# Layer-1 projection weights split ahead of time into a DRAM stash during the layer-0 MLP, then reloaded as ready hi/lo tiles

A Trainium2 kernel in Tile, reviewed for correctness before it was run.

## The reference

~~~python
import jax, jax.numpy as jnp
from jax import lax
import numpy as np
D_MODEL = 1024
BATCH = 1
SEQ = 512
DEPTH = 2
N_META = 16
MIX_WIDTH = D_MODEL
ATTN_WIDTH = MIX_WIDTH // 2
CONV_WIDTH = MIX_WIDTH - ATTN_WIDTH
HEAD_DIM = 64
N_Q_HEADS = ATTN_WIDTH // HEAD_DIM
N_KV_HEADS = 2
GROUP = N_Q_HEADS // N_KV_HEADS
KV_WIDTH = N_KV_HEADS * HEAD_DIM
CONV_GROUPS = 8
CONV_K = 3
WINDOW = 128
BLOCK = 128
LEAD_PAD = BLOCK - N_META
ROPE_THETA = 500000.0
ROT_DIM = HEAD_DIM // 4
D_FF = 4 * D_MODEL
IN_WIDTH = ATTN_WIDTH + 2 * KV_WIDTH + 3 * CONV_WIDTH
EPS = 1e-6
kernel_name = 'hymba_swa_sink_shortconv_sandwich'
def rmsnorm(x, g):
    x32 = x.astype(jnp.float32)
    y = x32 * lax.rsqrt(jnp.mean(x32 * x32, axis=-1, keepdims=True) + EPS)
    return y.astype(x.dtype) * g.astype(x.dtype)
def rope_tables(n_pos):
    pos = jnp.arange(n_pos, dtype=jnp.float32)
    inv_freq = jnp.power(jnp.float32(ROPE_THETA), -jnp.arange(0, ROT_DIM, 2, dtype=jnp.float32) / ROT_DIM)
    ang = pos[:, None] * inv_freq[None, :]
    return jnp.cos(ang), jnp.sin(ang)
def partial_rope(t, cos, sin):
    half = ROT_DIM // 2
    t32 = t[..., :ROT_DIM].astype(jnp.float32)
    t1, t2 = t32[..., :half], t32[..., half:]
    c, s = cos[None, :, None, :], sin[None, :, None, :]
    rot = jnp.concatenate([t1 * c - t2 * s, t2 * c + t1 * s], axis=-1).astype(t.dtype)
    return jnp.concatenate([rot, t[..., ROT_DIM:]], axis=-1)
def sliding_window_gqa_sinks(q, k, v, sink):
    bsz, L = q.shape[0], q.shape[1]
    pad = ((0, 0), (LEAD_PAD, 0), (0, 0), (0, 0))
    q, k, v = jnp.pad(q, pad), jnp.pad(k, pad), jnp.pad(v, pad)
    Lp = L + LEAD_PAD
    nb = Lp // BLOCK
    qb = q.reshape(bsz, nb, BLOCK, N_KV_HEADS, GROUP, HEAD_DIM)
    def band(t):
        tb = t.reshape(bsz, nb, BLOCK, N_KV_HEADS, HEAD_DIM)
        prev = jnp.pad(tb, ((0, 0), (1, 0), (0, 0), (0, 0), (0, 0)))[:, :-1]
        return jnp.concatenate([prev, tb], axis=2)
    kw, vw = band(k), band(v)
    s = jnp.einsum('bnqhgd,bnkhd->bnhgqk', qb, kw,
                   preferred_element_type=jnp.float32) * (HEAD_DIM ** -0.5)
    blk = jnp.arange(nb)[:, None, None]
    qpos = blk * BLOCK + jnp.arange(BLOCK)[None, :, None]
    kpos = (blk - 1) * BLOCK + jnp.arange(2 * BLOCK)[None, None, :]
    mask = (kpos <= qpos) & (qpos - kpos < WINDOW) & (kpos >= LEAD_PAD)
    s = jnp.where(mask[None, :, None, None], s, -jnp.inf)
    sk = sink.astype(jnp.float32).reshape(1, 1, N_KV_HEADS, GROUP, 1, 1)
    m = jnp.maximum(jnp.max(s, axis=-1, keepdims=True), sk)
    e = jnp.exp(s - m)
    p = e / (jnp.sum(e, axis=-1, keepdims=True) + jnp.exp(sk - m))
    o = jnp.einsum('bnhgqk,bnkhd->bnqhgd', p.astype(v.dtype), vw)
    return o.reshape(bsz, Lp, N_Q_HEADS * HEAD_DIM)[:, LEAD_PAD:]
def short_gated_conv(b_gate, c_gate, h, w):
    u = c_gate * h
    y = lax.conv_general_dilated(u, w[:, None, :].astype(u.dtype), window_strides=(1,),
                                 padding=[(CONV_K - 1, 0)],
                                 dimension_numbers=('NWC', 'WIO', 'NWC'),
                                 feature_group_count=CONV_WIDTH)
    return b_gate * y
def setup_inputs(seed: int = 0) -> dict:
    key = jax.random.key(seed)
    ks = jax.random.split(key, 16)
    f32 = jnp.float32
    def nrm(k, shape, scale):
        return jax.random.normal(k, shape, f32) * scale
    def gain(k, shape):
        return 1.0 + 0.05 * jax.random.normal(k, shape, f32)
    return {
        'x': nrm(ks[0], (BATCH, SEQ, D_MODEL), 1.0),
        'meta_tokens': nrm(ks[1], (N_META, D_MODEL), 1.0),
        'mix_pre_g': gain(ks[2], (DEPTH, D_MODEL)),
        'w_in': nrm(ks[3], (DEPTH, D_MODEL, IN_WIDTH), D_MODEL ** -0.5),
        'conv_w': nrm(ks[4], (DEPTH, CONV_K, CONV_WIDTH), CONV_K ** -0.5),
        'sinks': nrm(ks[5], (DEPTH, N_Q_HEADS), 0.5),
        'attn_out_g': gain(ks[6], (DEPTH, ATTN_WIDTH)),
        'conv_out_g': gain(ks[7], (DEPTH, CONV_WIDTH)),
        'w_out': nrm(ks[8], (DEPTH, MIX_WIDTH, D_MODEL), MIX_WIDTH ** -0.5),
        'mix_post_g': gain(ks[9], (DEPTH, D_MODEL)),
        'mlp_pre_g': gain(ks[10], (DEPTH, D_MODEL)),
        'w_up': nrm(ks[11], (DEPTH, D_MODEL, D_FF), D_MODEL ** -0.5),
        'w_down': nrm(ks[12], (DEPTH, D_FF, D_MODEL), D_FF ** -0.5),
        'mlp_post_g': gain(ks[13], (DEPTH, D_MODEL)),
    }
def reference(x, meta_tokens, mix_pre_g, w_in, conv_w, sinks, attn_out_g, conv_out_g,
              w_out, mix_post_g, mlp_pre_g, w_up, w_down, mlp_post_g):
    bsz = x.shape[0]
    meta = jnp.broadcast_to(meta_tokens[None].astype(x.dtype), (bsz, N_META, D_MODEL))
    h = jnp.concatenate([meta, x], axis=1)
    L = h.shape[1]
    cos, sin = rope_tables(L)
    s_q = ATTN_WIDTH
    s_k = s_q + KV_WIDTH
    s_v = s_k + KV_WIDTH
    s_b = s_v + CONV_WIDTH
    s_c = s_b + CONV_WIDTH
    for l in range(DEPTH):
        a = rmsnorm(h, mix_pre_g[l])
        proj = a @ w_in[l]
        q = proj[..., :s_q].reshape(bsz, L, N_Q_HEADS, HEAD_DIM)
        k = proj[..., s_q:s_k].reshape(bsz, L, N_KV_HEADS, HEAD_DIM)
        v = proj[..., s_k:s_v].reshape(bsz, L, N_KV_HEADS, HEAD_DIM)
        b_gate = proj[..., s_v:s_b]
        c_gate = proj[..., s_b:s_c]
        hc = proj[..., s_c:]
        q = partial_rope(q, cos, sin)
        k = partial_rope(k, cos, sin)
        y_attn = sliding_window_gqa_sinks(q, k, v, sinks[l])
        y_conv = short_gated_conv(b_gate, c_gate, hc, conv_w[l])
        y = jnp.concatenate([rmsnorm(y_attn, attn_out_g[l]),
                             rmsnorm(y_conv, conv_out_g[l])], axis=-1)
        h = h + rmsnorm(y @ w_out[l], mix_post_g[l])
        a = rmsnorm(h, mlp_pre_g[l])
        f = jnp.square(jax.nn.relu(a @ w_up[l])) @ w_down[l]
        h = h + rmsnorm(f, mlp_post_g[l])
    return h[:, N_META:]
_drawn_inputs = setup_inputs
def setup_inputs(seed=0):
    import zlib
    import numpy as np
    out = dict(_drawn_inputs(seed))
    spreads = {}
    factors = {'sinks': 8.0}
    for name, (base, spread) in spreads.items():
        noise = np.random.default_rng([zlib.crc32(name.encode()), seed]).standard_normal(out[name].shape)
        drawn = base * np.exp(spread * noise) if base else spread * noise
        out[name] = __import__('jax').numpy.asarray(drawn.astype(out[name].dtype))
    for name, factor in factors.items():
        out[name] = (out[name] * factor).astype(out[name].dtype)
    return out
~~~

## The kernel before

This version passed the check below.

~~~python
from contextlib import ExitStack
import numpy as np
import concourse.bass as bass
from concourse import mybir
from concourse._compat import with_exitstack
F32 = mybir.dt.float32
F32R = mybir.dt.float32r
AF = mybir.ActivationFunctionType
ALU = mybir.AluOpType
P = 128
D = 1024
KT = D // P
NM = 16
L = 528
LP = 640
PAD = 112
NCH = 4
CAP, PCAP = 7, 5
NA = 5
SCORES_AT = 4
PERIODS = (2, 2, 2, 2, 2, 2, 2, 2)
AHEAD = 3
EPS = 1e-6
NEG = -1.0e30
RA = (0, 272)
RB = (272, 528)
XA = (16, 272)
G_PRE, G_ATT, G_CONV, G_POST, G_MPRE, G_MPOST, G_CW, G_N = 0, 8, 12, 16, 24, 32, 40, 52
@with_exitstack
def trunk_kernel(ctx, tc, xT, gains, sinkb, sinkm, rope, masks, maskm, ident_in, w_in, w_out, w_up, w_down, outT):
    nc = tc.nc
    ACT, DVE, POOL, PE = nc.scalar, nc.vector, nc.gpsimd, nc.tensor
    ACT.preload_act_table_set("natural_log_exp_and_others")
    cp = ctx.enter_context(tc.tile_pool(name="cp", bufs=1))
    wp = ctx.enter_context(tc.tile_pool(name="wp", bufs=1))
    tp = ctx.enter_context(tc.tile_pool(name="tp", bufs=1))
    pp = ctx.enter_context(tc.tile_pool(name="pp", bufs=8, space=bass.MemoryType.PSUM))
    def bank():
        return pp.tile([P, 512], F32, tag="ps", name="ps")
    def tmp(w=272):
        return tp.tile([P, 272], F32, tag="t", name="t", bufs=8)[:, :w]
    h = cp.tile([P, KT, L], F32, name="h")
    z = cp.tile([P, KT, L], F32, name="z")
    a_hi = cp.tile([P, KT, L], F32R, name="a_hi")
    a_lo = cp.tile([P, KT, L], F32R, name="a_lo")
    f_hi = cp.tile([P, KT, L], F32R, name="f_hi")
    f_lo = cp.tile([P, KT, L], F32R, name="f_lo")
    kk = cp.tile([P, 2, LP], F32R, name="kk")
    k_hi, k_lo = kk[:, 0, :], kk[:, 1, :]
    vv = cp.tile([P, 5, 2, P], F32R, name="vv")
    gt = cp.tile([P, 2, G_N], F32, name="gt")
    sb = cp.tile([P, 2, 8], F32, name="sb")
    sm = cp.tile([64, 2, 2], F32, name="sm")
    rt = cp.tile([P, L], F32, name="rt")
    ct, st, r2, sws = z[:, 4, :], z[:, 5, :], z[:, 7, :], (z[:, 6, :], z[:, 3, :], z[:, 2, :])
    qm = cp.tile([P, 2, 64], F32R, name="qm")
    tx = cp.tile([P, 4, L // 2], F32R, name="tx0")
    mk = cp.tile([P, 256], F32, name="mk")
    mkm = cp.tile([64, NM], F32, name="mkm")
    ident = cp.tile([P, P], F32, name="ident")
    ones = cp.tile([P, 2, P], F32, name="ones")
    epst = cp.tile([P, 4], F32, name="epst")
    blocks = []
    for l in range(2):
        blocks += [("in", l, 512), ("in", l, 640)]
        blocks += [("q", l, j) for j in range(4)]
        for jp in range(2):
            for base in (1280, 1792, 768):
                blocks += [("in", l, base + 256 * jp + 128 * m) for m in range(2)]
        blocks += [("out", l, m) for m in range(8)]
        for c in range(NCH):
            if c:
                blocks += [("upx", l, (8 * c + 2 * m, n)) for m in range(4) for n in range(7)]
            else:
                blocks += [("up", l, 8 * c + m) for m in range(8)]
            blocks += [("down", l, (c, m)) for m in range(8)]
    size = lambda i: 1 if blocks[i][0] == "upx" else 2
    prepared = []
    last_load = []
    used = [0]
    done = [0]
    taken = [0]
    cap = [CAP]
    def half():
        return wp.tile([P, 4, P], F32, tag="wraw", name="wraw", bufs=5)
    def cast(raw, hi, lo):
        ACT.activation(hi, raw, AF.Copy)
        DVE.tensor_tensor(lo, raw, hi.bitcast(F32), ALU.subtract)
    pair = {}
    def prep_pair(l, m, n):
        if n == 0:
            for name, k, mm in (("A11", 0, m), ("A21", 0, m + 1), ("A22", 4, m + 1), ("A12", 4, m)):
                pair[name] = half()
                nc.sync.dma_start(pair[name], w_up[l].rearrange("(k p) m -> p k m", p=P)[:, k:k + 4, P * mm:P * mm + P])
        flat = lambda t: t.rearrange("p k m -> p (k m)")
        f = wp.tile([P, KT, P], F32R, tag="w", name="wf", bufs=2 * CAP)
        if n == 1:
            pair["S1"], pair["S2"] = (utile()[:, :512].rearrange("p (k m) -> p k m", k=4) for _ in range(2))
            DVE.tensor_tensor(pair["S1"], pair["A21"], pair["A22"], ALU.add)
            DVE.tensor_tensor(pair["S2"], pair["A11"], pair["S1"], ALU.subtract)
        if n == 2:
            pair["S3"] = pair["A21"]
            DVE.tensor_tensor(pair["S3"], pair["A21"], pair["A11"], ALU.subtract)
        if n == 6:
            pair["S4"] = pair["S2"]
            DVE.tensor_tensor(pair["S4"], pair["A12"], pair["S2"], ALU.add)
        cast(pair[("A11", "S2", "S3", "S1", "A12", "A22", "S4")[n]], f[:, 0:4, :], f[:, 4:8, :])
        prepared.append((f[:, 0:4, :], f[:, 4:8, :]))
    def prep(beside=None):
        if len(prepared) == len(blocks):
            return
        taken[0] += size(len(prepared))
        kind, l, sub = blocks[len(prepared)]
        if kind == "upx":
            return prep_pair(l, *sub)
        hi = wp.tile([P, KT, P], F32R, tag="w", name="whi", bufs=2 * CAP)
        lo = wp.tile([P, KT, P], F32R, tag="w", name="wlo", bufs=2 * CAP)
        raws = []
        for i in range(2):
            raw = half()
            raws.append(raw)
            ks = slice(4 * i, 4 * i + 4)
            dma = nc.sync.dma_start
            if kind == "out":
                col = slice(P * sub, P * sub + P)
                if i == 0:
                    for g in range(2):
                        dma(raw[g * 64:(g + 1) * 64], w_out[l, g * 256:(g + 1) * 256, col].rearrange("(j p) m -> p j m", p=64))
                else:
                    dma(raw, w_out[l, 512:1024, col].rearrange("(k p) m -> p k m", p=P))
            elif kind == "q":
                for g in range(2):
                    last_load[:] = [dma(raw[:, :, 64 * g:64 * g + 64], w_in[l].rearrange("(k p) m -> p k m", p=P)[
                        :, ks, 256 * g + 64 * sub:256 * g + 64 * sub + 64])]
            elif kind == "down":
                c, m = sub
                dma(raw, w_down[l, c * 1024:(c + 1) * 1024, P * m:P * m + P].rearrange("(k p) m -> p k m", p=P)[:, ks, :])
            else:
                src, off = (w_in, sub) if kind == "in" else (w_up, P * sub)
                last_load[:] = [dma(raw, src[l].rearrange("(k p) m -> p k m", p=P)[:, ks, off:off + P])]
            if beside:
                beside[2 * i]()
                cast(raw, hi[:, ks, :], lo[:, ks, :])
                beside[2 * i + 1]()
        if not beside:
            for i in range(2):
                ks = slice(4 * i, 4 * i + 4)
                cast(raws[i], hi[:, ks, :], lo[:, ks, :])
        prepared.append((hi, lo))
    def wtile():
        used[0] += 1
        return used[0] - 1
    def wtiles(n):
        return [wtile() for _ in range(n)]
    def refill(most=9):
        while len(prepared) < len(blocks) and taken[0] + size(len(prepared)) <= 2 * cap[0] and most:
            prep()
            most -= 1
    def tile_done(most=9):
        taken[0] -= size(done[0])
        done[0] += 1
        refill(most)
    def mm3(ps, whi, wlo, ahi, alo, first, last, onto=False):
        PE.matmul(ps, whi, ahi, start=first, stop=False, skip_group_check=onto)
        PE.matmul(ps, whi, alo, start=False, stop=False, skip_group_check=onto)
        PE.matmul(ps, wlo, ahi, start=False, stop=last, skip_group_check=onto)
    def mm2(ps, a, b, first, last):
        for n in range(2):
            PE.matmul(ps, a[n], b[n], start=first and n == 0, stop=last and n == 1)
    def mms(items, act, hooks={}):
        banks = [bank() for _ in items]
        items = [(prepared[w], r, ev) for w, r, ev in items]
        for k in range(KT):
            ahi, alo = act(k)
            for (w, (t0, t1), _), ps in zip(items, banks):
                mm3(ps[:, :t1 - t0], w[0][:, k, :], w[1][:, k, :], ahi[:, t0:t1], alo[:, t0:t1], k == 0, k == KT - 1)
            if k in hooks:
                hooks[k]()
        return [lambda ev=ev, ps=ps, n=t1 - t0: ev(ps[:, :n]) for (_, (t0, t1), ev), ps in zip(items, banks)]
    def gemm(item, act):
        for ev in mms([item], act):
            ev()
    def act_a(k):
        return a_hi[:, k, :], a_lo[:, k, :]
    def act_f(k):
        return f_hi[:, k, :], f_lo[:, k, :]
    def act_y(k):
        s = k + 4 if k < 4 else k - 4
        return f_hi[:, s, :], f_lo[:, s, :]
    def meansq(acc, which, more=None):
        n = acc.shape[1]
        ps = bank()[:, :n]
        PE.matmul(ps, ones[:, which, :], acc, start=True, stop=more is None)
        if more is not None:
            PE.matmul(ps, ones[:, which, :], more, start=False, stop=True)
        return ps
    def chain(w, out, eps=EPS):
        n = out.shape[1]
        ln, y0, t1 = tmp(n), tmp(n), tmp(n)
        i = 0 if eps else 3
        ACT.activation(ln, w, AF.Ln, scale=-2.0, bias=epst[:, i:i + 1])
        ACT.activation(y0, ln, AF.Exp, scale=-0.5)
        ACT.activation(t1, y0, AF.Square)
        DVE.scalar_tensor_tensor(t1, w, -0.5 * eps, t1, ALU.add, ALU.mult)
        DVE.scalar_tensor_tensor(out, t1, 1.5, y0, ALU.add, ALU.mult)
    def utile():
        return tp.tile([P, L + 2], F32, tag="u", name="u", bufs=2)
    def stile(n):
        return tp.tile([P, 272], F32, tag="s", name="s", bufs=2)[:, :n]
    pend = []
    def flush():
        while pend:
            pend.pop(0)()
    accs = {}
    held = set()
    last_sq = []
    def new_acc(name):
        accs[name] = tp.tile([P, L], F32, tag="acc", name="acc", bufs=2)
        held.discard(name)
    def add_sq(name, first, src, r, eng=None):
        t0, t1 = r
        acc = accs[name][:, t0:t1]
        if first and name not in held:
            ACT.activation(acc, src, AF.Square)
        else:
            sq = tmp(t1 - t0) if t1 - t0 <= 272 else utile()[:, :t1 - t0]
            ACT.activation(sq, src, AF.Square)
            return (eng or DVE).tensor_tensor(acc, acc, sq, ALU.add)
    def split(hi, lo, src):
        ACT.activation(hi, src, AF.Copy)
        DVE.tensor_tensor(lo, src, hi.bitcast(F32), ALU.subtract)
    def hold(name):
        new_acc(name)
        held.add(name)
    def pre_rstd(r, name):
        t0, t1 = r
        w = meansq(accs["h"][:, t0:t1], 0)
        if name not in held:
            hold(name)
        acc = accs[name][:, t0:t1]
        if name == "c":
            chain(w, rt[:, t0:t1])
            ACT.activation(acc, w, AF.Identity, scale=-8 * EPS, bias=epst[:, 2:3])
        else:
            ACT.activation(acc, w, AF.Square, scale=-2 * (8 * EPS) ** 0.5, bias=epst[:, 1:2])
    class Post:
        def __init__(self, l, col, r, nxt):
            self.l, self.col, self.r, self.nxt = l, col, r, nxt
            self.late = None
        def start(self):
            t0, t1 = self.r
            self.s = stile(t1 - t0)
            chain(meansq(accs["z"][:, t0:t1], 0, last_sq.pop() if last_sq else None), self.s, EPS if self.col == G_POST else 0.0)
            held.discard("z")
        def step(self, k):
            t0, t1 = self.r
            hk = h[:, k, t0:t1]
            t = tmp(t1 - t0)
            c = self.col + k
            if self.col == G_POST or self.nxt is None:
                self.dve = DVE.tensor_tensor(t, z[:, k, t0:t1], self.s, ALU.mult)
            else:
                self.dve = DVE.scalar_tensor_tensor(t, z[:, k, t0:t1], gt[:, self.l, c:c + 1], self.s, ALU.mult, ALU.mult)
            DVE.tensor_tensor(hk, hk, t, ALU.add)
            if self.nxt is None:
                self.store(nc.sync, k)
                return
            l2, c2 = self.nxt
            g = gt[:, l2, c2 + k:c2 + k + 1]
            self.act = ACT.activation(a_hi[:, k, t0:t1], hk, AF.Copy, scale=g)
            add_sq("h", k == 0, hk, self.r)
            self.flush()
            def late():
                DVE.scalar_tensor_tensor(a_lo[:, k, t0:t1], hk, g, a_hi[:, k, t0:t1].bitcast(F32), ALU.mult, ALU.subtract)
            self.late = late
        def store(self, queue, k):
            t0, t1 = self.r
            queue.dma_start(outT.rearrange("(k p) t -> p k t", p=P)[:, k, t0 - NM:t1 - NM], h[:, k, t0:t1])
        def finish(self):
            t0, t1 = self.r
            n = t1 - t0
            self.start()
            both = self.s.unsqueeze(1).to_broadcast([P, 2, n])
            for k in range(0, KT, 2):
                t = utile()[:, :2 * n].rearrange("p (k t) -> p k t", k=2)
                hk = h[:, k:k + 2, t0:t1]
                DVE.tensor_tensor(t, z[:, k:k + 2, t0:t1], both, ALU.mult)
                DVE.tensor_tensor(hk, hk, t, ALU.add)
                (nc.sync, nc.scalar)[k // 2 % 2].dma_start(
                    outT.rearrange("(k p) t -> p k t", p=P)[:, k:k + 2, t0 - NM:t1 - NM], hk)
        def flush(self):
            if self.late:
                self.late()
            self.late = None
        def steps(self, i):
            self.step(2 * i)
            self.step(2 * i + 1)
            if i == 3:
                self.flush()
    class Start(Post):
        def start(self):
            pass
        def step(self, k):
            t0, t1 = self.r
            hk = h[:, k, t0:t1]
            g = gt[:, 0, G_PRE + k:G_PRE + k + 1]
            self.act = ACT.activation(a_hi[:, k, t0:t1], hk, AF.Copy, scale=g)
            self.flush()
            def late():
                DVE.scalar_tensor_tensor(a_lo[:, k, t0:t1], hk, g, a_hi[:, k, t0:t1].bitcast(F32), ALU.mult, ALU.subtract)
            self.late = late
        pool = None
        def load(self, i):
            t0, t1 = self.r
            nc.sync.dma_start(h[:, 2 * i:2 * i + 2, t0:t1], xT.rearrange("(k p) t -> p k t", p=P)[:, 2 * i:2 * i + 2, t0:t1])
        def sums(self, i):
            for k in (2 * i, 2 * i + 1):
                s = add_sq("h", k == 0, h[:, k, self.r[0]:self.r[1]], self.r)
                self.pool = s if k == 3 else self.pool
        def steps(self, i):
            super().steps(i)
            if self.r == RB:
                self.sums(i)
    ACT.dma_start(gt, gains)
    POOL.memset(ones[:, 0, :], -0.5 / 1024)
    warm = bank()
    for n in range(10):
        PE.matmul(warm[:, :P], ones[:, 0, :], ones[:, 0, :], start=True, stop=True)
    POOL.memset(ones[:, 1, :], -0.5 / 512)
    for i, c in enumerate((EPS, EPS * (8 * EPS) ** 0.5, 4 * EPS * EPS, 0.0)):
        POOL.memset(epst[:, i:i + 1], c)
    new_acc("h")
    def first_tiles(act, pB, rA, rB, nxt):
        items, tables, pcap, norm = nxt
        w = wtiles(NA)
        iA, iB = items(w, 0), items(w, 1)
        evs = []
        def rstd_a():
            pre_rstd(rA, norm)
            tables(0)
        initial = isinstance(pB, Start)
        at = (2, 4) if initial else (3, 5)
        groups = [(i,) for i in range(NA)] if initial else [(0, 1, 2), (3,), (4,)]
        steps = iter(range(4))
        for group in groups:
            i = group[0]
            hooks = {}
            if i == 0:
                hooks = {1 if initial else 4: pB.start}
            if i == at[0]:
                hooks = {at[1]: rstd_a}
            if not initial:
                evs += mms([iA[j] for j in group], act, hooks)
            elif i == 0:
                evs += mms(iA[:2], act)
            elif i >= 2:
                evs += mms([iA[i]], act, hooks)
            for n in (0, 1)[:1 if initial else 2]:
                m = next(steps, None)
                if m is not None:
                    pB.steps(m)
            ready = [evs] if initial else [evs[:3]] if i == at[0] else [[ev] for ev in evs]
            if i >= at[0]:
                for run in ready:
                    waiting = pend[:]
                    pend.clear()
                    for ev in run:
                        ev()
                    for f in waiting:
                        f()
                evs = [] if initial else evs[3:] if i == at[0] else []
        cap[0] = pcap
        evs = mms(iB[:3], act)
        pre_rstd(rB, norm)
        tables(1)
        flush()
        for ev in evs:
            ev()
            tile_done()
        for i in range(3, NA):
            waiting = pend[:]
            pend.clear()
            gemm(iB[i], act)
            for f in waiting:
                f()
            tile_done()
    def boundary(l, w, act, col, post, nxt):
        rA, rB = xrange(l)
        pA, pB = post(rA), post(rB)
        add = col == G_MPOST
        col = (l, col)
        n = len(w)
        for i in range(n):
            ev, = mms([(w[i], rB, z_evac(8 - n + i, rB, add, True, col))], act, {7: pA.start} if i == 0 else {})
            ev()
            if 0 < i < 5:
                pA.steps(i - 1)
            if 0 < i < 5 and nxt:
                with tc.issue_after(pA.dve.ins), tc.issue_after(pA.act.ins):
                    tile_done(1)
            else:
                tile_done(1)
        if nxt is None:
            pB.finish()
            return
        first_tiles(act_a, pB, rA if post(rA).nxt[0] == l else RA, rB, nxt)
    def xrange(l):
        return (RA if l == 0 else XA, RB)
    def z_evac(m, r, add, final, col):
        t0, t1 = r
        l, c = col
        g = gt[:, l, c + m:c + m + 1]
        def ev(ps):
            zz = z[:, m, t0:t1]
            if add:
                DVE.tensor_tensor(zz, zz, ps, ALU.add)
                if final and l == 1 and m == 7 and r == RB:
                    sq = tmp(t1 - t0)
                    ACT.activation(sq, zz, AF.Square)
                    last_sq.append(sq)
                elif final:
                    add_sq("z", m == 0, zz, r)
                if final:
                    if l == 1:
                        ACT.activation(zz, zz, AF.Copy, scale=g)
            elif final:
                ACT.activation(zz, ps, AF.Copy, scale=g)
                add_sq("z", m == 0, ps, r)
            else:
                ACT.activation(zz, ps, AF.Copy)
        return ev
    class Mixer:
        def __init__(self, l):
            self.l = l
            self.xr = xrange(l)
            self.v_later = []
            self.nsw = {}
        def tables(self, n):
            t0, t1 = (RA, RB)[n]
            nc.sync.dma_start(ct[:, t0:t1], rope[0][:, t0:t1])
            nc.sync.dma_start(st[:, t0:t1], rope[1][:, t0:t1])
            ACT.activation(r2[:, t0:t1], rt[:, t0:t1], AF.Square)
            DVE.tensor_tensor(ct[:, t0:t1], ct[:, t0:t1], rt[:, t0:t1], ALU.mult)
            DVE.tensor_tensor(st[:, t0:t1], st[:, t0:t1], rt[:, t0:t1], ALU.mult)
            for sw in sws:
                POOL.memset(sw[:, t0:t1], 0.0)
        def rope_evac(self, parts, r, meta=None):
            t0, t1 = r
            def ev(ps):
                n = t1 - t0
                raw = tmp(n)
                ACT.activation(raw, ps, AF.Copy)
                n2 = self.nsw.setdefault(t1, 0)
                sw = sws[n2 % 3][:, t0:t1]
                self.nsw[t1] += 1
                for b in (0, 64):
                    nc.sync.dma_start(sw[b:b + 8, :], raw[b + 8:b + 16, :])
                    nc.sync.dma_start(sw[b + 8:b + 16, :], raw[b:b + 8, :])
                def rest():
                    u = tmp(n)
                    DVE.tensor_tensor(u, sw, st[:, t0:t1], ALU.mult)
                    DVE.tensor_tensor(raw, raw, ct[:, t0:t1], ALU.mult)
                    DVE.tensor_tensor(raw, raw, u, ALU.add)
                    parts(raw)
                    if meta is not None:
                        cs = slice(meta * NM, meta * NM + NM)
                        split(qm[:, 0, cs], qm[:, 1, cs], raw[:, 0:NM])
                pend.append(rest)
            return ev
        def v_evac(self, n):
            t0, t1 = (RA, RB)[n]
            def ev(ps):
                vT = utile()
                pad = PAD if n == 0 else 0
                if pad:
                    POOL.memset(vT[:, :pad], 0.0)
                DVE.tensor_tensor(vT[:, pad:pad + t1 - t0], ps, rt[:, t0:t1], ALU.mult)
                b0, nb = (0, 3) if n == 0 else (3, 2)
                def later():
                    bk = bank()
                    for b in range(nb):
                        PE.transpose(bk[:, b * P:(b + 1) * P], vT[:, b * P:(b + 1) * P], ident)
                    split(vv[:, b0:b0 + nb, :, 0:64], vv[:, b0:b0 + nb, :, 64:P],
                          bk[:, :nb * P].rearrange("p (b g c) -> p b g c", b=nb, g=2))
                self.v_later.append(later)
            return ev
        def k_evac(self, n):
            t0, t1 = (RA, RB)[n]
            cols = slice(PAD + t0, PAD + t1)
            def parts(raw):
                split(k_hi[:, cols], k_lo[:, cols], raw)
            return self.rope_evac(parts, (t0, t1))
        def q_evac(self, j, n):
            t0, t1 = self.xr[n]
            return self.rope_evac(lambda raw: split(f_hi[:, j, t0:t1], f_lo[:, j, t0:t1], raw), (t0, t1), j if t0 == 0 else None)
        def items(self, w, n):
            r = (RA, RB)[n]
            return [(w[0], r, self.k_evac(n)), (w[1], r, self.v_evac(n)),
                    ] + [(w[2 + j], self.xr[n], self.q_evac(j, n)) for j in range(NA - 2)]
    def mixer(l, mx, mlp_first):
        xr = xrange(l)
        cr = (RA if l == 0 else (NM - 2, RA[1]), RB)
        new_acc("a")
        yat = z
        def softmax(S, nh, sink, rows, keys, mxt):
            ng = tp.tile([P, 4], F32, tag="ng", name="ng", bufs=4)[:rows, :nh]
            dn = tp.tile([P, 4], F32, tag="dn", name="dn", bufs=4)[:rows, :nh]
            se = tp.tile([P, 4], F32, tag="se", name="se", bufs=4)[:rows, :nh]
            DVE.tensor_tensor(mxt, mxt, sink, ALU.max)
            DVE.tensor_scalar(ng, mxt, -1.0, None, ALU.mult)
            DVE.tensor_tensor(se, sink, mxt, ALU.subtract)
            ACT.activation(se, se, AF.Exp)
            for i in range(nh):
                ACT.activation(S[:, i, keys], S[:, i, keys], AF.Exp, bias=ng[:, i:i + 1], accum_out=dn[:, i:i + 1])
            def rest():
                DVE.tensor_tensor(dn, dn, se, ALU.add)
                DVE.reciprocal(dn, dn)
                for i in range(nh):
                    if i % 2 and nh == 4:
                        ACT.activation(S[:, i, keys], S[:, i, keys], AF.Copy, scale=dn[:, i:i + 1])
                    else:
                        DVE.tensor_scalar(S[:, i, keys], S[:, i, keys], dn[:, i:i + 1], None, ALU.mult)
            pend.append(rest)
        def masked(out, ps, mask, mxt):
            DVE.tensor_tensor_reduce(out=out, in0=ps, in1=mask, scale=0.125, scalar=NEG, op0=ALU.add, op1=ALU.max,
                                     accum_out=mxt)
        sbufs, pbufs = {}, {}
        def mm3_heads(outs, q, k):
            for n, (a, b) in enumerate(((0, 0), (0, 1), (1, 0))):
                for g in range(2):
                    rows = slice(64 * g, 64 * g + 64)
                    PE.matmul(outs[g], q[a][rows], k[b][rows], start=n == 0, stop=n == 2)
        def scores(i, jp):
            S = wp.tile([P, 4, L // 2], F32, tag="x", name="S", bufs=3)[:, :, :256]
            mxt = tp.tile([P, 4], F32, tag="mx", name="mx", bufs=4)
            q0 = NM + 128 * i
            ks = slice(128 * i, 128 * i + 256)
            keys = slice(PAD if i == 0 else 0, 256)
            if i == 0:
                POOL.memset(S[:, :, :PAD], 0.0)
            bks = [bank() for _ in range(2)]
            for jj in range(2):
                mm3_heads([bk[:, jj * 256:(jj + 1) * 256] for bk in bks],
                          [f[:, 2 * jp + jj, q0:q0 + 128] for f in (f_hi, f_lo)], (k_hi[:, ks], k_lo[:, ks]))
            for g in range(2):
                for jj in range(2):
                    n = 2 * g + jj
                    masked(S[:, n, keys], bks[g][:, jj * 256:(jj + 1) * 256][:, keys], mk[:, keys], mxt[:, n:n + 1])
            softmax(S, 4, sb[:, l, 4 * jp:4 * jp + 4], P, keys, mxt)
            sbufs[(i, jp)] = S
        def pT():
            return wp.tile([P, 2, 512], F32R, tag="w", name="p", bufs=2 * CAP)
        def transp(i, jp):
            S = sbufs.pop((i, jp))
            pbufs[(i, jp)] = []
            for kb in range(2):
                bk = bank()
                for j in range(4):
                    PE.transpose(bk[:, j * P:(j + 1) * P], S[:, j, kb * P:(kb + 1) * P], ident)
                p = pT()
                split(p[:, 0, :], p[:, 1, :], bk)
                pbufs[(i, jp)].append((p[:, 0, :], p[:, 1, :]))
        def attend(i, jp):
            ybk = bank()
            ps = pbufs.pop((i, jp))
            for g in range(2):
                cols = slice(256 * g, 256 * g + 256)
                for kb, (phi, plo) in enumerate(ps):
                    mm2(ybk[:, cols], (vv[:, i + kb, g, :],) * 2, (phi[:, cols], plo[:, cols]), kb == 0, kb == 1)
            q0 = NM + 128 * i
            y = pT()[:64, 0].bitcast(F32)
            ACT.activation(y, ybk[64:P], AF.Copy)
            for g in range(2):
                cols = slice(256 * g, 256 * g + 256)
                DVE.tensor_tensor(yat[64 * g:64 * g + 64, 2 * jp:2 * jp + 2, q0:q0 + 128],
                                  ybk[:64, cols].rearrange("p (j q) -> p j q", j=2),
                                  y[:, cols].rearrange("p (j q) -> p j q", j=2), ALU.add)
        def meta_scores():
            S = stile(256)[:64].rearrange("p (a b) -> p a b", a=2)
            mxt = tp.tile([P, 4], F32, tag="mx", name="mx", bufs=4)[:64, :2]
            keys = slice(PAD, P)
            POOL.memset(S[:, :, :PAD], 0.0)
            bks = [bank() for _ in range(2)]
            mm3_heads([bk[:64, 0:P] for bk in bks], (qm[:, 0, :], qm[:, 1, :]), (k_hi[:, 0:P], k_lo[:, 0:P]))
            for g in range(2):
                masked(S[:, g, keys], bks[g][:64, keys], mkm, mxt[:, g:g + 1])
            softmax(S, 2, sm[:, l, :], 64, keys, mxt)
            sbufs["m"] = S
        def meta_transp():
            S = sbufs.pop("m")
            bk = bank()
            for g in range(2):
                PE.transpose(bk[:, g * 64:(g + 1) * 64], S[:, g, :], ident[:64, :64])
            p = pT()
            split(p[:, 0, :P], p[:, 1, :P], bk[:, :P])
            pbufs["m"] = (p[:, 0, :P], p[:, 1, :P])
        def meta_attend():
            ps = pbufs.pop("m")
            ybk = bank()
            y = pT()[:64, 0, :P].bitcast(F32)
            for g in range(2):
                mm2(ybk[:, g * 64:(g + 1) * 64], (vv[:, 0, g, :],) * 2, [p[:, g * 64:(g + 1) * 64] for p in ps], True, True)
            ACT.activation(y, ybk[64:P, :P], AF.Copy)
            for g in range(2):
                cols = slice(g * 64, (g + 1) * 64)
                DVE.tensor_tensor(yat[cols, 0:4, 0:NM], ybk[:64, cols].rearrange("p (j q) -> p j q", j=4),
                                  y[:, cols].rearrange("p (j q) -> p j q", j=4), ALU.add)
        us = {}
        def c_evac(j, r):
            t0, t1 = r
            def ev(ps):
                if j not in us:
                    us[j] = utile()
                    POOL.memset(us[j][:, 0:2], 0.0)
                DVE.tensor_tensor(us[j][:, 2 + t0:2 + t1], ps, r2[:, t0:t1], ALU.mult)
            return ev
        def h_evac(j, r):
            t0, t1 = r
            def ev(ps):
                u = us[j]
                DVE.tensor_tensor(u[:, 2 + t0:2 + t1], u[:, 2 + t0:2 + t1], ps, ALU.mult)
                def taps():
                    w = [gt[:, l, G_CW + 4 * x + j:G_CW + 4 * x + j + 1] for x in range(3)]
                    first = max(t0, xr[0][0])
                    y = z[:, 4 + j, first:t1]
                    ACT.activation(y, u[:, 2 + first:2 + t1], AF.Copy, scale=w[2])
                    for x in (1, 0):
                        DVE.scalar_tensor_tensor(y, u[:, x + first:x + t1], w[x], y, ALU.mult, ALU.add)
                pend.append(taps)
            return ev
        def b_evac(j, r):
            t0, t1 = r
            def ev(ps):
                y = z[:, 4 + j, t0:t1]
                DVE.tensor_tensor(y, y, ps, ALU.mult)
                add_sq("c", j == 0, y, r)
            return ev
        def group_norm(src, dst, name, col, r):
            t0, t1 = r
            box = []
            def factor():
                box.append(stile(t1 - t0))
                chain(meansq(accs[name][:, t0:t1], 1), box[0], 0.0 if name == "c" else EPS)
            def out(j):
                y = tmp(t1 - t0)
                DVE.scalar_tensor_tensor(y, z[:, src + j, t0:t1], gt[:, l, col + j:col + j + 1], box[0], ALU.mult, ALU.mult)
                hi, lo = f_hi[:, dst + j, t0:t1], f_lo[:, dst + j, t0:t1]
                ACT.activation(hi, y, AF.Copy)
                box[1:] = [lambda: DVE.tensor_tensor(lo, y, hi.bitcast(F32), ALU.subtract)]
            def step(j):
                late = box[1:]
                if j < 4:
                    out(j)
                for f in late:
                    f()
            return [factor] + [lambda j=j: step(j) for j in range(5)]
        def attn_sums(r):
            t0, t1 = r
            for j in range(4):
                add_sq("a", j == 0, yat[:, j, t0:t1], r)
        def attn_norm(n):
            return group_norm(0, 4, "a", G_ATT, xr[n])
        def conv_norm(n):
            return group_norm(4, 0, "c", G_CONV, xr[n])
        def at_once(steps):
            return lambda: [f() for f in steps]
        plan = [("q", j, n) for j in range(NA - 2, 4) for n in range(2)]
        for jp in range(2):
            for kind in "chb":
                t = [(kind, 2 * jp + m, n) for m in range(2) for n in range(2)]
                if kind == "b" and jp == 1:
                    t = [t[0], t[2], t[1], t[3]]
                plan += t
        between = {}
        def put(i, *fs):
            between.setdefault(i, []).extend(fs)
        order = [(i, jp) for i in range(4) for jp in range(2)]
        S = [lambda i=i, jp=jp: scores(i, jp) for i, jp in order]
        T = [lambda i=i, jp=jp: transp(i, jp) for i, jp in order]
        A = [lambda i=i, jp=jp: attend(i, jp) for i, jp in order]
        put(0, mx.v_later[0])
        put(2, mx.v_later[1])
        at = SCORES_AT
        for n in range(AHEAD):
            put(at + n, S[n])
        if l == 0:
            put(at + 2, meta_scores)
            put(at + 8, meta_transp)
            put(at + 9, meta_attend)
        pos = at + AHEAD + 1
        for n in range(8):
            put(pos, T[n])
            put(pos + 1, A[n])
            if n == 3:
                put(pos + 1, lambda: attn_sums(xr[0]))
                put(pos + 4, *attn_norm(0))
            if n == 7:
                put(pos + 1, lambda: attn_sums(RB))
            if n + AHEAD < 8:
                put(pos + 1, S[n + AHEAD])
            pos += PERIODS[n]
        tiles = {}
        for i, (kind, j, n) in enumerate(plan):
            if (kind, j) not in tiles:
                tiles[(kind, j)] = wtile()
            r = (xr if kind in "qb" else cr)[n]
            ev = {"q": lambda: mx.q_evac(j, n), "c": lambda: c_evac(j, r), "h": lambda: h_evac(j, r),
                  "b": lambda: b_evac(j, r)}[kind]()
            waiting = pend[:]
            pend.clear()
            gemm((tiles[(kind, j)], r, ev), act_a)
            for f in waiting:
                f()
            if n == 1:
                tile_done()
            for f in between.pop(i, []):
                f()
        for i in sorted(between):
            for f in between[i]:
                f()
        flush()
        held.discard("c")
        new_acc("z")
        new_acc("h")
        cap[0] = CAP
        refill()
        w = wtiles(6)
        evs = mms([(w[m], xr[0], z_evac(m, xr[0], False, True, (l, G_POST))) for m in range(4)], act_y,
                  {0: at_once(conv_norm(0)), 4: at_once(attn_norm(1)), 6: at_once(conv_norm(1))})
        for ev in evs:
            ev()
        for m in range(4, 6):
            gemm((w[m], xr[0], z_evac(m, xr[0], False, True, (l, G_POST))), act_y)
        for m in range(2):
            gemm((w[m], xr[1], z_evac(m, xr[1], False, True, (l, G_POST))), act_y)
            tile_done()
        for m in range(6, 8):
            w.append(wtile())
            gemm((w[m], xr[0], z_evac(m, xr[0], False, True, (l, G_POST))), act_y)
        boundary(l, w[2:], act_y, G_POST, lambda r: Post(l, G_POST, r, (l, G_MPRE)), mlp_first)
    def f_evac(m, r):
        t0, t1 = r
        def ev(ps):
            f = tmp(t1 - t0) if t1 - t0 <= 272 else utile()[:, :t1 - t0]
            DVE.tensor_scalar(f, ps, 0.0, None, ALU.max)
            ACT.activation(f, f, AF.Square)
            split(f_hi[:, m, t0:t1], f_lo[:, m, t0:t1], f)
        return ev
    txs = {}
    def fast(l):
        n = L // 2 if l == 0 else 256
        c0 = xrange(l)[0][0]
        N0, N1 = slice(c0, c0 + n), slice(c0 + n, c0 + 2 * n)
        view = lambda t: t.rearrange("p a b -> p (a b)")[:, :4 * n].rearrange("p (k t) -> p k t", k=4)
        tv = [view(kk), view(vv.rearrange("p a b c -> p a (b c)"))] + [t[:, :, :n] for t in [tx, *txs[l]]]
        T = {"T1": (a_hi[:, 0:4, N1], a_lo[:, 0:4, N1]), "T2": tv[0:2], "T3": tv[2:4], "T4": tv[4:6]}
        for name, ks, N in (("B11", slice(0, 4), N0), ("B21", slice(4, 8), N0), ("B22", slice(4, 8), N1)):
            T[name] = (a_hi[:, ks, N], a_lo[:, ks, N])
        return N0, N1, T
    def fast_sums(l, k):
        N0, N1, T = fast(l)
        n = N0.stop - N0.start
        g1, g2 = (gt[:, l, G_MPRE + i:G_MPRE + i + 1] for i in (k, k + 4))
        d, x, t2, t3, t4 = (tmp(n) for _ in range(5))
        parts = lambda name: [t[:, k, :] for t in T[name]]
        DVE.tensor_tensor(d, h[:, k, N1], h[:, k, N0], ALU.subtract)
        ACT.activation(x, h[:, k + 4, N1], AF.Copy, scale=g2)
        hi, lo = parts("T1")
        ACT.activation(hi, d, AF.Copy, scale=g1)
        DVE.scalar_tensor_tensor(t2, d, g1, x, ALU.mult, ALU.subtract)
        DVE.scalar_tensor_tensor(lo, d, g1, hi.bitcast(F32), ALU.mult, ALU.subtract)
        DVE.scalar_tensor_tensor(t3, h[:, k, N1], g1, x, ALU.mult, ALU.subtract)
        split(*parts("T2"), t2)
        DVE.scalar_tensor_tensor(t4, h[:, k + 4, N0], g2, t2, ALU.mult, ALU.add)
        split(*parts("T3"), t3)
        split(*parts("T4"), t4)
    def fast_pair(l, m):
        N0, N1, T = fast(l)
        n = N0.stop - N0.start
        b1, b6, b7, b5 = (bank()[:, :n] for _ in range(4))
        def product(ps, name, onto=False):
            whi, wlo = prepared[wtile()]
            hi, lo = T[name]
            for k in range(4):
                mm3(ps, whi[:, k, :], wlo[:, k, :], hi[:, k, :], lo[:, k, :], not onto and k == 0, k == 3, onto)
            tile_done()
        def plus(a, ps):
            t = tmp(n)
            DVE.tensor_tensor(t, a, ps, ALU.add)
            return t
        def out(x, m, N):
            ACT.activation(x, x, AF.Relu)
            ACT.activation(x, x, AF.Square)
            split(f_hi[:, m, N], f_lo[:, m, N], x)
        product(b1, "B11")
        p1 = tmp(n)
        ACT.activation(p1, b1, AF.Copy)
        product(b6, "T2")
        u2 = plus(p1, b6)
        product(b7, "T3")
        u3 = plus(u2, b7)
        product(b5, "T1")
        out(plus(u3, b5), m + 1, N1)
        product(b1, "B21", True)
        x = tmp(n)
        DVE.tensor_scalar(x, b1, 0.0, None, ALU.max)
        ACT.activation(x, x, AF.Square)
        split(f_hi[:, m, N0], f_lo[:, m, N0], x)
        product(b7, "T4", True)
        out(plus(u2, b7), m + 1, N0)
        product(b5, "B22", True)
        out(plus(u2, b5), m, N1)
    def mlp_items(l):
        xr = xrange(l)
        return (lambda w, n: [(w[m], xr[n], f_evac(m, xr[n])) for m in range(NA)]), (lambda n: None), CAP, "z"
    def mlp(l, nxt, first):
        xr = xrange(l)
        full = xr if l == 0 else [(xr[0][0], xr[1][1])]
        def one(evac, act):
            w = wtile()
            for r in full:
                gemm((w, r, evac(r)), act)
            tile_done()
        txs[l] = [wp.tile([P, 4, L // 2], F32R, tag="x", name="tx", bufs=3) for _ in range(3)]
        for c in range(NCH):
            if c == 0:
                for m in range(NA, 8):
                    one(lambda r: f_evac(m, r), act_a)
            else:
                for m in range(0, 8, 2):
                    fast_pair(l, m)
            last = c == NCH - 1
            if last:
                new_acc("h")
            for m in range(2 if last else 8):
                one(lambda r: z_evac(m, r, c > 0, last, (l, G_MPOST)), act_f)
                if c == 0 and m < 4:
                    fast_sums(l, m)
        if nxt is not None:
            clear_pad()
        w = wtiles(6)
        for m in range(6):
            gemm((w[m], xr[0], z_evac(2 + m, xr[0], True, True, (l, G_MPOST))), act_f)
        boundary(l, w, act_f, G_MPOST, lambda r: Post(l, G_MPOST, r, nxt), first)
    def clear_pad():
        POOL.memset(kk[:, :, :PAD].bitcast(F32), 0.0)
    m0, m1 = Mixer(0), Mixer(1)
    first = [(m.items, m.tables, PCAP, "c") for m in (m0, m1)]
    sA, sB = Start(0, 0, RA, (0, 0)), Start(0, 0, RB, (0, 0))
    prep((lambda: sA.load(0), lambda: sA.steps(0), lambda: sA.load(1), lambda: sA.steps(1)))
    prep((lambda: sA.load(2), lambda: sA.steps(2), lambda: sA.load(3), lambda: sA.steps(3)))
    for i in range(4):
        prep()
        with tc.issue_after(last_load[0].ins):
            sB.load(i)
        sA.sums(i)
    refill()
    with tc.issue_after(sA.pool.ins):
        POOL.dma_start(ident, ident_in)
        POOL.dma_start(sb, sinkb)
        POOL.dma_start(sm, sinkm)
        POOL.dma_start(mk, masks)
        POOL.dma_start(mkm, maskm)
    clear_pad()
    first_tiles(act_a, sB, RA, RB, first[0])
    mixer(0, m0, mlp_items(0))
    mlp(0, (1, G_PRE), first[1])
    mixer(1, m1, mlp_items(1))
    mlp(1, None, None)
def _rope_tables():
    pos = np.arange(L, dtype=np.float32)
    inv = np.power(np.float32(500000.0), -np.arange(0, 16, 2, dtype=np.float32) / np.float32(16))
    ang = (pos[None, :] * inv[:, None]).astype(np.float32)
    c, s = np.cos(ang).astype(np.float32), np.sin(ang).astype(np.float32)
    t = np.zeros((2, P, L), np.float32)
    t[0] = 1.0
    for b in (0, 64):
        t[0, b:b + 8], t[0, b + 8:b + 16] = c, c
        t[1, b:b + 8], t[1, b + 8:b + 16] = -s, s
    return t
def _masks():
    i = np.arange(P)[:, None]
    j = np.arange(256)[None, :]
    m = np.where((j <= i + P) & (j > i), 0.0, NEG).astype(np.float32)
    t = (np.arange(64) % NM)[:, None]
    mm = np.where(np.arange(NM)[None, :] <= t, 0.0, NEG).astype(np.float32)
    return m, mm
def _columns(v):
    return v.reshape(v.shape[0], -1, P).transpose(2, 0, 1)
def kernel(**inputs):
    import concourse.bacc as _bacc
    import concourse.tile as _tile
    from concourse.bass_utils import run_bass_kernel_spmd as _run
    a = {k: np.asarray(v) for k, v in inputs.items()}
    xT = np.ascontiguousarray(np.concatenate([a["meta_tokens"], a["x"][0]], axis=0).T)
    att = a["attn_out_g"].reshape(2, 2, 4, 64).transpose(1, 3, 0, 2).reshape(P, 2, 4)
    cw = a["conv_w"].reshape(2, 3, 4, P).transpose(3, 0, 1, 2).reshape(P, 2, 12)
    gains = np.ascontiguousarray(np.concatenate(
        [_columns(a["mix_pre_g"]), att, _columns(a["conv_out_g"]), _columns(a["mix_post_g"]),
         _columns(a["mlp_pre_g"]), _columns(a["mlp_post_g"]), cw], axis=2))
    sinkb = np.ascontiguousarray(np.broadcast_to(
        a["sinks"].reshape(2, 2, 2, 2).transpose(0, 2, 1, 3).reshape(1, 2, 8), (P, 2, 8)))
    sinkm = np.ascontiguousarray(np.repeat(a["sinks"].reshape(2, 2, 4).transpose(2, 0, 1), NM, axis=0))
    masks, maskm = _masks()
    arrays = {
        "xT": xT, "gains": gains, "sinkb": sinkb, "sinkm": sinkm, "rope": _rope_tables(), "masks": masks,
        "maskm": maskm, "ident": np.eye(P, dtype=np.float32),
        "w_in": np.ascontiguousarray(a["w_in"]), "w_out": np.ascontiguousarray(a["w_out"]),
        "w_up": np.ascontiguousarray(a["w_up"]), "w_down": np.ascontiguousarray(a["w_down"]),
    }
    nc = _bacc.Bacc("TRN2", target_bir_lowering=False, num_devices=1, dynamic_dma_scratch_size=1024)
    args = [nc.dram_tensor(f"in_{n}", v.shape, mybir.dt.from_np(v.dtype), kind="ExternalInput").ap()
            for n, v in arrays.items()]
    args.append(nc.dram_tensor("outT", (D, 512), F32, kind="ExternalOutput").ap())
    with _tile.TileContext(nc, schedule_with_timeline_sim=True) as tc:
        trunk_kernel(tc, *args)
    r = _run(nc, [{f"in_{n}": v for n, v in arrays.items()}], core_ids=[0])
    return np.ascontiguousarray(r.results[0]["outT"].T)[None]
~~~

## The change

Layer 1's mixer spends ScalarE and VectorE time splitting every weight tile into float32r hi and lo parts. This version does that split for the layer-1 `in`, `q` and `out` blocks during the layer-0 MLP, one half block after each GEMM. Each half is staged in `sr`, split into `sf` and stored to a DRAM tile. In layer 1, `prep` then loads the hi and lo tiles directly by DMA and needs no cast.

~~~diff
--- before.py
+++ after.py
@@ -59,8 +59,11 @@
     mkm = cp.tile([64, NM], F32, name="mkm")
     ident = cp.tile([P, P], F32, name="ident")
     ones = cp.tile([P, 2, P], F32, name="ones")
     epst = cp.tile([P, 4], F32, name="epst")
+    sr = cp.tile([P, 4, P], F32, name="sr")
+    sf = cp.tile([P, 2, 4, P], F32R, name="sf")
+    dp = ctx.enter_context(tc.tile_pool(name="dp", bufs=1, space=bass.MemoryType.DRAM))
     blocks = []
     for l in range(2):
         blocks += [("in", l, 512), ("in", l, 640)]
         blocks += [("q", l, j) for j in range(4)]
@@ -105,8 +108,46 @@
             pair["S4"] = pair["S2"]
             DVE.tensor_tensor(pair["S4"], pair["A12"], pair["S2"], ALU.add)
         cast(pair[("A11", "S2", "S3", "S1", "A12", "A22", "S4")[n]], f[:, 0:4, :], f[:, 4:8, :])
         prepared.append((f[:, 0:4, :], f[:, 4:8, :]))
+    def load_half(queue, raw, kind, l, sub, i):
+        ks = slice(4 * i, 4 * i + 4)
+        dma = queue.dma_start
+        if kind == "out":
+            col = slice(P * sub, P * sub + P)
+            if i == 0:
+                for g in range(2):
+                    dma(raw[g * 64:(g + 1) * 64], w_out[l, g * 256:(g + 1) * 256, col].rearrange("(j p) m -> p j m", p=64))
+            else:
+                dma(raw, w_out[l, 512:1024, col].rearrange("(k p) m -> p k m", p=P))
+        elif kind == "q":
+            for g in range(2):
+                last_load[:] = [dma(raw[:, :, 64 * g:64 * g + 64], w_in[l].rearrange("(k p) m -> p k m", p=P)[
+                    :, ks, 256 * g + 64 * sub:256 * g + 64 * sub + 64])]
+        elif kind == "down":
+            c, m = sub
+            dma(raw, w_down[l, c * 1024:(c + 1) * 1024, P * m:P * m + P].rearrange("(k p) m -> p k m", p=P)[:, ks, :])
+        else:
+            src, off = (w_in, sub) if kind == "in" else (w_up, P * sub)
+            last_load[:] = [dma(raw, src[l].rearrange("(k p) m -> p k m", p=P)[:, ks, off:off + P])]
+    stashed = {}
+    to_stash = [(b, i) for b in blocks if b[1] == 1 and b[0] in ("in", "q", "out") for i in range(2)]
+    def stash():
+        if not to_stash:
+            return
+        if not stashed:
+            stashed[None] = None
+            return stash_load()
+        (kind, l, sub), i = to_stash.pop(0)
+        cast(sr, sf[:, 0], sf[:, 1])
+        t = dp.tile([P, 2, 4, P], F32R, name=f"st_{kind}_{sub}_{i}")
+        ACT.dma_start(t.bitcast(F32), sf.bitcast(F32))
+        stashed.setdefault((kind, l, sub), []).append(t)
+        stash_load()
+    def stash_load():
+        if to_stash:
+            block, i = to_stash[0]
+            load_half(ACT, sr, *block, i)
     def prep(beside=None):
         if len(prepared) == len(blocks):
             return
         taken[0] += size(len(prepared))
@@ -114,31 +155,21 @@
         if kind == "upx":
             return prep_pair(l, *sub)
         hi = wp.tile([P, KT, P], F32R, tag="w", name="whi", bufs=2 * CAP)
         lo = wp.tile([P, KT, P], F32R, tag="w", name="wlo", bufs=2 * CAP)
+        if (kind, l, sub) in stashed:
+            src = stashed[(kind, l, sub)]
+            for n, t in enumerate((hi, lo)):
+                for i in range(2):
+                    nc.sync.dma_start(t[:, 4 * i:4 * i + 4, :].bitcast(F32), src[i][:, n].bitcast(F32))
+            prepared.append((hi, lo))
+            return
         raws = []
         for i in range(2):
             raw = half()
             raws.append(raw)
             ks = slice(4 * i, 4 * i + 4)
-            dma = nc.sync.dma_start
-            if kind == "out":
-                col = slice(P * sub, P * sub + P)
-                if i == 0:
-                    for g in range(2):
-                        dma(raw[g * 64:(g + 1) * 64], w_out[l, g * 256:(g + 1) * 256, col].rearrange("(j p) m -> p j m", p=64))
-                else:
-                    dma(raw, w_out[l, 512:1024, col].rearrange("(k p) m -> p k m", p=P))
-            elif kind == "q":
-                for g in range(2):
-                    last_load[:] = [dma(raw[:, :, 64 * g:64 * g + 64], w_in[l].rearrange("(k p) m -> p k m", p=P)[
-                        :, ks, 256 * g + 64 * sub:256 * g + 64 * sub + 64])]
-            elif kind == "down":
-                c, m = sub
-                dma(raw, w_down[l, c * 1024:(c + 1) * 1024, P * m:P * m + P].rearrange("(k p) m -> p k m", p=P)[:, ks, :])
-            else:
-                src, off = (w_in, sub) if kind == "in" else (w_up, P * sub)
-                last_load[:] = [dma(raw, src[l].rearrange("(k p) m -> p k m", p=P)[:, ks, off:off + P])]
+            load_half(nc.sync, raw, kind, l, sub, i)
             if beside:
                 beside[2 * i]()
                 cast(raw, hi[:, ks, :], lo[:, ks, :])
                 beside[2 * i + 1]()
@@ -207,8 +238,9 @@
         return tp.tile([P, L + 2], F32, tag="u", name="u", bufs=2)
     def stile(n):
         return tp.tile([P, 272], F32, tag="s", name="s", bufs=2)[:, :n]
     pend = []
+    last_ev = []
     def flush():
         while pend:
             pend.pop(0)()
     accs = {}
@@ -412,9 +444,9 @@
         g = gt[:, l, c + m:c + m + 1]
         def ev(ps):
             zz = z[:, m, t0:t1]
             if add:
-                DVE.tensor_tensor(zz, zz, ps, ALU.add)
+                last_ev[:] = [DVE.tensor_tensor(zz, zz, ps, ALU.add)]
                 if final and l == 1 and m == 7 and r == RB:
                     sq = tmp(t1 - t0)
                     ACT.activation(sq, zz, AF.Square)
                     last_sq.append(sq)
@@ -426,9 +458,9 @@
             elif final:
                 ACT.activation(zz, ps, AF.Copy, scale=g)
                 add_sq("z", m == 0, ps, r)
             else:
-                ACT.activation(zz, ps, AF.Copy)
+                last_ev[:] = [ACT.activation(zz, ps, AF.Copy)]
         return ev
     class Mixer:
         def __init__(self, l):
             self.l = l
@@ -742,9 +774,9 @@
         t0, t1 = r
         def ev(ps):
             f = tmp(t1 - t0) if t1 - t0 <= 272 else utile()[:, :t1 - t0]
             DVE.tensor_scalar(f, ps, 0.0, None, ALU.max)
-            ACT.activation(f, f, AF.Square)
+            last_ev[:] = [ACT.activation(f, f, AF.Square)]
             split(f_hi[:, m, t0:t1], f_lo[:, m, t0:t1], f)
         return ev
     txs = {}
     def fast(l):
@@ -819,8 +851,11 @@
         def one(evac, act):
             w = wtile()
             for r in full:
                 gemm((w, r, evac(r)), act)
+                if l == 0:
+                    with tc.issue_after(last_ev[0].ins):
+                        stash()
             tile_done()
         txs[l] = [wp.tile([P, 4, L // 2], F32R, tag="x", name="tx", bufs=3) for _ in range(3)]
         for c in range(NCH):
             if c == 0:
~~~

## The check

The check is the build for the chip, then a run in the instruction-level simulator with its race detector on. The run must end, and the outputs must be finite and agree with the reference within bounds. The ways it can end:

A. it passes
B. a data race: two accesses to the same memory (SBUF, PSUM or DRAM) that nothing orders, a PSUM bank conflict among them
C. a semaphore race: a wait that different increments can meet, or an increment or clear that is not ordered with a wait and can change what the wait sees
D. deadlock or hang: instructions wait on each other for ever, whether the build finds the cycle, the simulator stops, or the run times out
E. NaN or inf turns up in an output or on the way
F. wrong values: finite, but they differ from the reference by more than the check allows
G. a read of memory that was never written or still holds another tile's data, or an access out of bounds
H. the build refuses the kernel: no space, an operand or instruction that the hardware rules do not allow, or a check of the builder such as low-precision accumulation
I. the chip stops the program with an error

## The review, before the run

**SBUF space.** The new `sr` costs 2048 B per partition and `sf` 4096 B.
- With 32 B padding, `cp` is 127776 B including these two.
- `wp` is 10240 + 57344 + 12672 = 80256 B.
- `tp` is about 19904 B.
- The total is about 227936 B. The limit is about 229376 − 1024 = 228352 B, using the Trainium skill's SBUF page (224 KiB active per partition) and `dynamic_dma_scratch_size=1024`.

It fits with a few hundred bytes to spare. A 64 B or 128 B padding of the many 16 B tiles would overflow, so this deserves the least trust.

**Stash count.** `one` calls `stash()` once per range in layer 0. That is 6 calls for c=0 up, 16 each for the c=0, 1 and 2 downs, and 4 for c=3, or 58 in all. The first call only loads. There are 26 blocks × 2 halves = 52 halves, stored in calls 2 to 53, so the last is stored before the c=2 downs end. `prep` runs at most 14 half units ahead. During the c=2 downs it is still inside the 28 `upx` blocks of c=3. No layer-1 block is therefore prepared with only one half in `stashed`, and `src[1]` always exists.

**`sr` and `sf`.** Both are single tiles reused 52 times.
- `load_half(ACT, sr, ...)` must wait for the previous `cast(sr, sf[:, 0], sf[:, 1])` on ScalarE and VectorE.
- That cast must wait for the previous `ACT.dma_start(t.bitcast(F32), sf.bitcast(F32))`.
- All of these go through tracked tiles, so Tile emits the waits.
- The two `q` loads cover all columns, and the two `out` i=0 loads cover all partitions. No byte of `sr` is read unwritten.

**DRAM tiles.** The name `st_{kind}_{sub}_{i}` is unique for all 52, since every `in` offset differs. If the default tag follows the given name, each tile has its own tag. One doubt is whether all could share one tag with `bufs=1` and the second store wait for a layer-1 read. The explicit unique name makes that unlikely. The write on the ACT queue and the read on the SP queue touch the same tracked tile, so a completion wait separates them.

**`w` slots.** `hi` and `lo` are still allocated in the old order, two per block, under the same `taken` and `cap` accounting. Only the writer changes, from ScalarE/VectorE to DMA. Each slot wait depends on readers earlier in the code, so program order remains feasible. The `issue_after(last_ev[0].ins)` edges also point backward. Every `gemm` that `one` calls sets `last_ev`, either in `f_evac` or in the `add` or plain-copy branch of `z_evac`.

**Dtypes.** The Trainium skill's DMA page says a float32r destination always casts and that casting needs the GpSimd queue. Every new DMA views both sides as F32, so these are plain copies on ACT and SP. One doubt is whether the build insists that a float32r matmul operand be written by a rounding instruction. The bits were already rounded by `cast`. The old `POOL.memset(kk[:, :, :PAD].bitcast(F32), 0.0)` also writes a float32r tile through an F32 view and passed, although a memset of zero is a weaker precedent than a DMA. `.bitcast` on a whole tile is new here, but whole tiles already accept `rearrange`.

**Layout and numerics.** `sf[:, 0]` is hi and `sf[:, 1]` is lo. The reload places `src[i][:, n]` into `t[:, 4 * i:4 * i + 4, :]` for `(hi, lo)`, matching `mm3`. `load_half` repeats the former address code. The split arithmetic is the same, so values should match bit for bit.

**Checked and safe.**
- `last_load` is overwritten by the stash only after its start-up use.
- Key `None` never matches a block.
- Layer-0, `up`, `upx` and `down` blocks never match `stashed`.
- In `boundary`, `tile_done(1)` under `issue_after` may now trace only SP DMAs, which simply adds no edge.
- PSUM use is unchanged.

Chances: A 0.73, B 0.03, C 0.01, D 0.05, E 0.01, F 0.02, G 0.02, H 0.12, I 0.01.

Forecast: A

## The result

The version passed the check. It also gave the right result on a Trainium2 chip.

## Which parts matter

Each of these was run through the same check:

- the change without its part at lines 123 to 140 (from `dma = nc.sync.dma_start`) of the kernel before: passed the check

## Why

The version built, ended without a reported race and gave matching values. The reasons below come from the code unless a run is named.

**Stash order against reload order.** The new branch in `prep` reads `src[i]` for both halves, so a block must be wholly stashed or not stashed at all.
- The stash has 26 blocks, or 52 halves. Call 1 of `stash()` only loads, so call 53 traces the last store.
- Layer 0 makes 6 calls in the c=0 ups and 16 in each of the c=0, 1 and 2 downs. That is 54 calls before chunk 3, and 58 in all.
- Chunk 3 consumes 28 `upx` units and 16 `down` units before layer 1. `refill` allows 14 units ahead (`2 * cap[0]`), so a two-unit layer-1 block needs 44 + 2 − 14 = 32 units done. That is reached at the `tile_done()` of the second `one` in chunk 3, after all 58 calls.

A slip that let `prep` reach a block with one half stored would fail on `src[1]` while the kernel was traced (not run).

**`sr` and `sf`.** Each has one buffer for 52 uses. `cast(sr, sf[:, 0], sf[:, 1])` reads the staged half. `ACT.dma_start(t.bitcast(F32), sf.bitcast(F32))` reads the result. `stash_load()` then overwrites `sr`. All operands are tracked tiles, so Tile orders each overwrite after its readers. The race detector reported nothing.

**DRAM tiles.** In code order the 52 stores come first and every reload later. The build found no deadlock; `name=f"st_{kind}_{sub}_{i}"` gives 52 distinct names. The passing version before does not settle how the default tag is chosen, because its `cp` tiles differ in variable as well as in name.

**`w` slots.** `hi` and `lo` are now first written by DMAs on the sync queue, which also carries the rope swaps (`nc.sync.dma_start(sw[b:b + 8, :], ...)`). Those DMAs can now wait for PE to finish with an older weight tile. `taken` falls only in `tile_done`, written after the matmuls that read the tile, so each such wait points backward in code.

**Space.** The listed tiles sum to 227936 B per partition at 32 B padding, against 228352 B by the review's limit. The build confirms a fit, not the exact margin. By the same arithmetic, a second `sr` buffer would add 2048 B and not fit (not run).

**Values.** The same `cast` produces hi and lo. The store and reload view both sides as F32, so bits are moved unchanged. Index `n` selects hi or lo, and `4 * i:4 * i + 4` the half. Swapping the halves would give finite wrong values; swapping hi and lo would make `mm3` lose the product of the true hi weight with `alo`, a smaller error (neither was run). The build accepts these float32r matmul operands, written by an F32-view DMA from a DRAM tile.

**The run with a part left out.** With `prep` keeping its inline load code in place of the `load_half` call, the check still passes. That shared use is therefore not what makes the version correct. The run says nothing about the stash itself.

Not settled: how much slack remains in SBUF, whether the `issue_after(last_ev[0].ins)` edges are needed for correctness, and whether the change is faster.

## On a chip

The reload of a half depends on its store having landed in DRAM, and the Trainium skill's DMA page says that issue order does not ensure this; only the completion semaphore does. A simulator pass leaves open whether the generated waits suffice under real DMA timing. The chip result stated above was right, which is evidence for this case, though nothing shown says how many runs it covers.

## The review in hindsight

The forecast was right. The deciding step was the count: 58 calls, 52 halves, last store in call 53, and `prep` still among the `upx` blocks of chunk 3. That closed the worst hazard, a block reloaded when only one half exists. The byte sum for SBUF was the other useful step, since it turned a worry about space into a stated margin that the build did not contradict.

Two places rested on less. The DRAM tiles were closed with "The explicit unique name makes that unlikely", which is a likelihood. No line of the code settles how the default tag is chosen; the build found no deadlock.

The `w` slots were closed with "program order remains feasible". The review did not say that the sync queue also carries the rope swap DMAs, which could queue behind a weight load waiting for a slot. The conclusion holds because `tile_done` follows the readers in code, but that queue deserved a line.

The doubt about float32r operands written by DMA was reasonable and was settled only by the run.

## What to carry to other kernels

When work is moved earlier and its result parked for later reuse, count the calls that fill the store and find the earliest point in code that reads it, including any prefetch depth. Check that a partly filled entry cannot be taken for a full one. When a tile's first writer changes from a compute engine to a DMA, look again at what else shares that DMA queue and whether each slot wait still points to code that comes earlier. Add up SBUF bytes whenever new fixed tiles join a nearly full pool.
